# A change to a kernel

A Trainium2 kernel in raw Bass. Each change is traced through the code before it is run; then its result is given, and at the end why.

## The inputs

From the reference program:

~~~python
D_MODEL = 1024
BATCH = 1
SEQ = 256
DEPTH = 1
CHUNK = 64
Q_BLOCK = 128
SB_HEAD_DIM = 64
SB_HEADS = D_MODEL // 128
SB_WIDTH = SB_HEADS * SB_HEAD_DIM
SSM_WIDTH = D_MODEL // 2
SSM_GROUP = 16
SSM_GROUPS = SSM_WIDTH // SSM_GROUP
SSM_STATE = 64
N_MEM = 256
XA_HEADS = 4
XA_HEAD_DIM = D_MODEL // XA_HEADS
D_FF = 11 * D_MODEL // 4
CONV_WIDTH = 3
RMS_EPS = 1e-6
IN_WIDTH = 3 * SB_WIDTH + SSM_WIDTH + 2 * D_MODEL
DEPTH_2 = 2
GRID_W = 64
CTX_LEN = 256
N_MIXERS = 2
N_HEADS = 8
HEAD_DIM = D_MODEL // N_HEADS
N_GROUPS = 4
EXPERTS_PER_GROUP = 8
N_EXPERTS = N_GROUPS * EXPERTS_PER_GROUP
TOP_K = 2
D_EXPERT = D_MODEL // 2
MOE_BLOCK = 128
N_MOD = 6
EPS = 1e-6
_drawn_inputs = setup_inputs
def setup_inputs(seed=0):
    out = dict(first_inputs(seed))
    for name, value in second_inputs(seed + 1).items():
        if name != "x":
            out[name + "_2"] = value
    return out
def setup_inputs(seed=0):
    import zlib
    import numpy as np
    out = dict(_drawn_inputs(seed))
    spreads = {}
    factors = {'b_gate': 8.0,
     'ssm_a_re': 8.0,
     'ssm_b_re': 3.762,
     'ssm_b_im': 3.493,
     'ssm_c_re': 3.444,
     'ssm_c_im': 3.526,
     'ssm_b_glu': 8.0,
     'ffn_conv_b': 6.322,
     'ctx_2': 3.96,
     'c_ctx_2': 5.771,
     'ada_b_2': 2.747,
     'norm_mix_2': 3.159,
     'norm_ffn_2': 3.941,
     'onorm_a_2': 8.0}
    for name, (base, spread) in spreads.items():
        noise = np.random.default_rng([zlib.crc32(name.encode()), seed]).standard_normal(out[name].shape)
        drawn = base * np.exp(spread * noise) if base else spread * noise
        out[name] = jnp.asarray(drawn.astype(out[name].dtype))
    for name, factor in factors.items():
        out[name] = (out[name] * factor).astype(out[name].dtype)
    return out
~~~

## The kernel

This version passes the check below. Parts that the changes do not touch are left out, as marked.

~~~python
from contextlib import ExitStack
import concourse.bass as bass
from concourse import mybir
from concourse.alu_op_type import AluOpType as ALU
F32 = mybir.dt.float32
U32 = mybir.dt.uint32
I32 = mybir.dt.int32
ACT = mybir.ActivationFunctionType
AX = mybir.AxisListType
P = 128
T = 256
TT = T // P
D = 1024
KC = D // P
# ... lines 15 to 27 left out
FC = D_FF // P
NH = 8
N_EXP, N_GRP, E_GRP = 32, 4, 8
# ... lines 31 to 41 left out
    def __init__(self, sem, step=1):
        self.sem, self.step, self.count, self.base = sem, step, 0, 0
    def tick(self):
        self.count += self.step
        return self.step
    def at(self, k):
        return self.base + self.step * k
class Kit:
    def __init__(self, nc, ctx, io):
        self.nc, self.ctx, self.io = nc, ctx, io
# ... lines 52 to 56 left out
        self.slot, self.before, self.first_expert_tile = [], [], {}
# ... lines 58 to 65 left out
    def sb(self, name, shape, dt=F32, ctx=None):
        return (ctx or self.ctx).enter_context(self.nc.sbuf_tensor(self.unique(name), shape, dt))
    def ps(self, name, shape, ctx, dt=F32):
        return ctx.enter_context(self.nc.psum_tensor(self.unique(name), shape, dt))
    def counter(self, name, step=1):
        name = SHARED.get(name, name)
        if name not in self.counters:
            self.counters[name] = Counter(self.ctx.enter_context(self.nc.semaphore(name)), step)
        return self.counters[name]
# ... lines 75 to 94 left out
    def issue(self, sp, done, until=None):
        while self.issued < (len(self.tiles) if until is None else until):
            g = self.issued
            slot, before = self.slot[g], self.before[g]
            if before >= done or self.ring[slot] is None:
                break
            if before >= 0:
                sp.wait_ge(self.products.sem, self.done_at[before])
            for off, shape, src in self.tiles[g]:
                dst = self.ring[slot][:, off:off + shape[0] * shape[1]]
                if len(src.shape) == 3:
                    dst = dst.rearrange("p (a n) -> p a n", a=shape[0])
                sp.dma_start(dst, src).then_inc(self.landed[slot], 16)
            self.issued += 1
# ... lines 109 to 113 left out
    def col(self, name, i=0):
        return self.params[:, self.cols[name] + i:self.cols[name] + i + 1]
def rows_of(w, c0, n):
    return w.rearrange("(k p) n -> p k n", p=P)[:, :, c0:c0 + n]
def queue_columns(K, w, n_total, n=512):
    for c in range(0, n_total, n):
        K.queue((0, (w.shape[0] // P, n), rows_of(w, c, n)))
def vector_rows(K):
# ... lines 122 to 124 left out
    for n in ("norm_mix_pre", "norm_mix_post", "norm_xa_pre", "norm_xa_post", "norm_mem",
# ... lines 126 to 143 left out
def stage_setup(K):
    nc, io = K.nc, K.io
    rows = vector_rows(K)
    n_rows = sum(a.shape[0] for _, a in rows)
    n_tiles = -(-n_rows // P)
    K.cols, pieces, at = {}, [], 0
    for name, a in rows:
        K.cols[name] = at
        done = 0
        while done < a.shape[0]:
            n = min(a.shape[0] - done, P - at % P)
            pieces.append((at // P, at % P, n, a[done:done + n]))
            done, at = done + n, at + n
    K.params = K.sb("params", [P, n_tiles * P])
    K.ident = K.sb("ident", [P, P])
    K.ones = K.sb("ones", [P, P])
    K.incl = K.sb("incl", [P, 2, P])
    K.after = K.sb("after", [P, P])
    K.xT = K.sb("xT", [P, KC, T])
    K.hT = K.sb("hT", [P, KC, T])
    K.rstd = K.sb("rstd", [P, T])
    K.epsb = K.sb("epsb", [P, 1])
    K.mods = [K.sb(f"mods{l}", [P, 2, 6 * KC]) for l in range(2)]
# ... lines 167 to 176 stand in the diff
        def _(sp):
            sp.dma_start(x_rows[:, :, :], io["x"][0].rearrange("(a p) d -> p a d", p=P)).then_inc(x_loads.sem, x_loads.tick())
            for t, r, n, a in pieces[:n_sync]:
# ... lines 180 to 191 stand in the diff
            pool.memset(K.ident[:, :], 0.0).then_inc(made.sem, made.tick())
            pool.memset(K.ones[:, :], 1.0).then_inc(made.sem, made.tick())
            pool.memset(K.epsb[:, :], EPS).then_inc(made.sem, made.tick())
            pool.wait_ge(made.sem, made.at(4))
            pool.affine_select(out=K.ident[:, :], in_=K.ident[:, :], compare_op=ALU.not_equal, fill=1.0,
                                       base=0, pattern=[[-1, P]], channel_multiplier=1).then_inc(made.sem, made.tick())
            pool.affine_select(out=K.incl[:, 0, :], in_=K.ones[:, :], compare_op=ALU.is_ge, fill=0.0,
                                       base=0, pattern=[[1, P]], channel_multiplier=-1).then_inc(made.sem, made.tick())
            pool.affine_select(out=K.incl[:, 1, :], in_=K.ones[:, :], compare_op=ALU.is_ge, fill=0.0,
                                       base=0, pattern=[[-1, P]], channel_multiplier=1).then_inc(made.sem, made.tick())
            pool.affine_select(out=K.after[:, :], in_=K.ones[:, :], compare_op=ALU.is_gt, fill=0.0,
                                       base=0, pattern=[[-1, P]], channel_multiplier=1).then_inc(made.sem, made.tick())
        quads = TT * KC // 4
        @block.tensor
        def _(pe):
            pe.wait_ge(made.sem, made.at(5))
            pe.wait_ge(x_loads.sem, x_loads.at(1))
            for q in range(quads + -(-n_tiles // 4)):
                if q >= 2:
                    pe.wait_ge(moved.sem, moved.at(q - 1))
                if q == quads:
                    pe.wait_ge(loads.sem, loads.at(len(pieces)))
                n = 4 if q < quads else min(4, n_tiles - 4 * (q - quads))
                for j in range(n):
                    if q < quads:
                        a, c = divmod(4 * q + j, KC)
                        src = x_rows[:, a, c * P:(c + 1) * P]
                    else:
# ... lines 220 to 228 stand in the diff
                    a, c = divmod(4 * q, KC)
                    dst = K.xT[:, c:c + 4, a * P:(a + 1) * P]
# ... lines 231 to 236 stand in the diff
    def load(self, eng, dram):
        landed = self.K.counter("rows_landed", 16)
        eng.dma_start(self.rows, dram.rearrange("(a p) d -> p a d", p=P)).then_inc(landed.sem, landed.tick())
    def begin(self, st):
        K = self.K
        self.landed, self.turned, self.moved = K.counter("rows_landed", 16), K.counter("rows_turned"), K.counter("rows_moved")
        self.squared, self.summed, self.rooted, self.normed = (K.counter(n) for n in (
            "norm_squared", "norm_summed", "norm_rooted", "norm_scaled"))
        self.ps = K.ps("rows_ps", [P, 2, 512], st)
    def turn(self, pe):
        pe.wait_ge(self.landed.sem, self.landed.count)
        for q in range(TT * KC // 4):
            if q >= 2:
                pe.wait_ge(self.moved.sem, self.moved.at(q - 1))
            for j in range(4):
                a, c = divmod(4 * q + j, KC)
                mm = pe.transpose(self.ps[:, q % 2, j * P:(j + 1) * P], self.rows[:, a, c * P:(c + 1) * P], self.K.ident[:, :])
            mm.then_inc(self.turned.sem, self.turned.tick())
    def sum(self, pe):
        for c in range(KC):
            if c % 4 == 0:
                pe.wait_ge(self.squared.sem, self.squared.at(c // 4 + 1))
            mm = pe.matmul(self.ps[:, 0, 0:T], self.K.ones[:, :], self.dst[:, c, :], start=c == 0, stop=c == KC - 1)
        mm.then_inc(self.summed.sem, self.summed.tick())
    def square(self, act):
        act.wait_ge(self.moved.sem, self.moved.at(4))
        for i in range(2):
            act.activation(self.dst[:, 4 * i:4 * i + 4, :], self.raw[:, 4 * i:4 * i + 4, :], ACT.Square,
                           scale=D ** -0.5).then_inc(self.squared.sem, self.squared.tick())
    def root(self, act):
        act.wait_ge(self.summed.sem, self.summed.at(1))
        act.activation(self.K.rstd[:, :], self.ps[:, 0, 0:T], ACT.Sqrt, bias=self.K.epsb[:, :]).then_inc(self.rooted.sem, self.rooted.tick())
    def shift_rows(self, act):
        for c in range(KC):
            act.wait_ge(self.normed.sem, self.normed.at(c + 1))
            act.activation(self.dst[:, c, :], self.dst[:, c, :], ACT.Identity, bias=self.shift(c))
    def on_dve(self, dve):
        K = self.K
        own = K.own["dve"]
        for q in range(TT * KC // 4):
            dve.wait_ge(self.turned.sem, self.turned.at(q + 1))
            a, c = divmod(4 * q, KC)
            dve.tensor_copy(self.raw[:, c:c + 4, a * P:(a + 1) * P],
                            self.ps[:, q % 2, :].rearrange("p (a n) -> p a n", n=P)).then_inc(self.moved.sem, self.moved.tick())
        dve.wait_ge(self.moved.sem, self.moved.at(4))
        dve.wait_ge(self.rooted.sem, self.rooted.at(1))
        dve.reciprocal(K.rstd[:, :], K.rstd[:, :]).then_inc(own.sem, own.tick())
        dve.wait_ge(own.sem, own.count)
        for c in range(KC):
            dve.scalar_tensor_tensor(out=self.dst[:, c, :], in0=self.raw[:, c, :], scalar=self.gain(c), in1=K.rstd[:, :],
                                     op0=ALU.mult, op1=ALU.mult).then_inc(self.normed.sem, self.normed.tick())
def stage_norm(K, src, dst, gain, shift=None, residual=None, post=None):
    nc = K.nc
    squared, summed, rooted, normed = (K.counter(n) for n in ("norm_squared", "norm_summed", "norm_rooted", "norm_scaled"))
    own = K.own["dve"]
    halves = 2
    with K.stage() as st:
        sq = dst if residual is None and src is not dst else K.sb("norm_sq", [P, KC, T], ctx=st)
        tmp = dst if residual is None else sq
        ss = K.ps("norm_ss", [P, 512], st)
        block = st.enter_context(nc.Block())
        n = KC // halves
        @block.scalar
        def _(act):
            for i in range(halves):
                act.activation(sq[:, i * n:(i + 1) * n, :], src[:, i * n:(i + 1) * n, :], ACT.Square,
                                          scale=D ** -0.5).then_inc(squared.sem, squared.tick())
            act.wait_ge(summed.sem, summed.at(1))
            act.activation(K.rstd[:, :], ss[:, 0:T], ACT.Sqrt, bias=K.epsb[:, :]).then_inc(rooted.sem, rooted.tick())
            if shift is not None:
                for c in range(KC):
                    act.wait_ge(normed.sem, normed.at(c + 1))
                    act.activation(dst[:, c, :], tmp[:, c, :], ACT.Identity, bias=shift(c))
        @block.tensor
        def _(pe):
            for c in range(KC):
                if c % n == 0:
                    pe.wait_ge(squared.sem, squared.at(c // n + 1))
                mm = pe.matmul(ss[:, 0:T], K.ones[:, :], sq[:, c, :], start=c == 0, stop=c == KC - 1)
            mm.then_inc(summed.sem, summed.tick())
        @block.vector
        def _(dve):
            dve.wait_ge(rooted.sem, rooted.at(1))
            dve.reciprocal(K.rstd[:, :], K.rstd[:, :]).then_inc(own.sem, own.tick())
            dve.wait_ge(own.sem, own.count)
            for c in range(KC):
                dve.scalar_tensor_tensor(out=tmp[:, c, :], in0=src[:, c, :], scalar=gain(c), in1=K.rstd[:, :],
                                                   op0=ALU.mult, op1=ALU.mult).then_inc(normed.sem, normed.tick())
        if residual is not None:
            @block.gpsimd
            def _(pool):
                for c in range(KC):
                    pool.wait_ge(normed.sem, normed.at(c + 1))
                    pool.tensor_tensor(dst[:, c, :], tmp[:, c, :], residual[:, c, :], ALU.add)
def stage_renorm(K, y, post, dst, pre, shift=None, fill=None):
    nc = K.nc
    squared, summed, rooted, scaled, normed, added, added_last = (K.counter(n) for n in (
# ... lines 334 to 339 left out
    with K.stage() as st:
        ss = K.ps("norm_ss", [P, 2, 512], st)
        ps = K.ps("linear_ps", [P, 4, 512], st) if fill else None
# ... lines 343 to 345 left out
        def _(act):
# ... lines 347 to 349 left out
            for i in range(2):
                act.activation(dst[:, 4 * i:4 * i + 4, :], y[:, 4 * i:4 * i + 4, :], ACT.Square,
                               scale=D ** -0.5).then_inc(squared.sem, squared.tick())
            act.wait_ge(summed.sem, summed.at(1))
            act.activation(K.rstd[:, :], ss[:, 0, 0:T], ACT.Sqrt, bias=K.epsb[:, :]).then_inc(rooted.sem, rooted.tick())
            for i in range(4):
# ... lines 356 to 360 left out
                act.activation(pair(dst, i), pair(K.xT, i), ACT.Square, scale=D ** -0.5).then_inc(squared.sem, squared.tick())
# ... lines 362 to 364 left out
            act.activation(K.rstd[:, :], ss[:, 1, 0:T], ACT.Sqrt, bias=K.epsb[:, :]).then_inc(rooted.sem, rooted.tick())
# ... lines 366 to 371 left out
        def _(pe):
# ... lines 373 to 380 left out
            for c in range(KC):
                if c % 4 == 0:
                    pe.wait_ge(squared.sem, squared.at(c // 4 + 1))
# ... lines 384 to 387 left out
            for c in range(KC):
                if c % 2 == 0:
                    pe.wait_ge(squared.sem, squared.at(2 + c // 2 + 1))
# ... lines 391 to 395 left out
        def _(dve):
            dve.wait_ge(rooted.sem, rooted.at(1))
            dve.reciprocal(K.rstd[:, :], K.rstd[:, :]).then_inc(own.sem, own.tick())
            dve.wait_ge(own.sem, own.count)
            for c in range(KC):
                dve.scalar_tensor_tensor(out=y[:, c, :], in0=y[:, c, :], scalar=post(c), in1=K.rstd[:, :],
                                         op0=ALU.mult, op1=ALU.mult).then_inc(scaled.sem, scaled.tick())
            dve.wait_ge(scaled.sem, scaled.at(KC))
            for c in range(by_pool, KC):
                dve.tensor_tensor(K.xT[:, c, :], y[:, c, :], K.xT[:, c, :], ALU.add).then_inc(added_last.sem, added_last.tick())
            dve.wait_ge(rooted.sem, rooted.at(2))
            dve.reciprocal(K.rstd[:, :], K.rstd[:, :]).then_inc(own.sem, own.tick())
# ... lines 408 to 412 left out
        def _(pool):
            for c in range(by_pool):
                pool.wait_ge(scaled.sem, scaled.at(c + 1))
                pool.tensor_tensor(K.xT[:, c, :], y[:, c, :], K.xT[:, c, :], ALU.add).then_inc(added.sem, added.tick())
# ... lines 417 to 419 left out
    K.used = g0 + tiles
def linear_stage(K, src, n_chunks, evac, kc=KC, per_tile=4, n=T, beside=None, token_major=()):
# ... lines 422 to 427 left out
        ps = K.ps("linear_ps", [P, banks, 512], st)
# ... lines 429 to 468 left out
    K.used = g0 + tiles
def stage_stick_breaking(K, qT, kT, v, oT):
# ... lines 471 to 474 left out
    scores, scaled, size, soft, masked, sums, arg, weights, causal, mixed, stored = (K.counter(x) for x in names)
    with K.stage() as st:
# ... lines 477 to 490 left out
        def _(pe):
            def make_scores(i):
                if i >= 1:
                    pe.wait_ge(scaled.sem, scaled.at(i))
# ... lines 495 to 531 left out
        def _(act):
            own = K.own["act"]
            def softplus_part(i):
# ... lines 535 to 538 left out
                act.activation(zs[:, b], z_ps[:, :, 0:W], ACT.Copy, scale=SB_DIM ** -0.5).then_inc(scaled.sem, scaled.tick())
                act.wait_ge(scaled.sem, scaled.at(i + 1))
                act.activation(ab[:, b], zs[:, b], ACT.Abs).then_inc(own.sem, own.tick())
                act.wait_ge(own.sem, own.count)
                act.activation(ab[:, b], ab[:, b], ACT.Exp, scale=-1.0).then_inc(own.sem, own.tick())
                act.wait_ge(own.sem, own.count)
                act.activation(ab[:, b], ab[:, b], ACT.Ln, bias=1.0).then_inc(size.sem, size.tick())
# ... lines 546 to 628 left out
def ssm_params(K, S, st):
    io = K.io
    loads = K.counter("ssm_loads", 16)
    made, turned, moved, angle, waved = (K.counter(x) for x in ("ssm_made", "rows_turned", "rows_moved", "ssm_angle", "ssm_waved"))
# ... lines 633 to 642 left out
    ps = K.ps("ssm_ps", [P, 3, 512], st)
# ... lines 644 to 646 left out
    def first_turns(pe):
        pe.wait_ge(made.sem, made.at(1))
        pe.transpose(ps[:, 0, 0:ST], ldr[:, :], K.ident[0:ST, 0:ST]).then_inc(turned.sem, turned.tick())
# ... lines 650 to 654 left out
    def turn_b(pe):
        pe.wait_ge(made.sem, made.at(3))
        pe.wait_ge(moved.sem, moved.at(3))
# ... lines 658 to 663 left out
    def angles(act):
        act.wait_ge(made.sem, made.at(2))
        act.activation(v(CO), v(PC), ACT.Sin, scale=turn).then_inc(angle.sem, angle.tick())
        act.activation(v(SI), v(PH), ACT.Sin, scale=turn).then_inc(angle.sem, angle.tick())
    def sines(act):
        act.wait_ge(made.sem, made.at(4))
        act.activation(S["sin"][:, :, :], rot[:, :, :], ACT.Sin, scale=turn).then_inc(waved.sem, waved.tick())
    def cosines(act):
        act.wait_ge(made.sem, made.at(5))
        act.activation(S["cos"][:, :, :], rot[:, :, :], ACT.Sin, scale=turn).then_inc(waved.sem, waved.tick())
    def programs(block):
# ... lines 675 to 709 left out
        def _(dve):
# ... lines 711 to 715 left out
            dve.tensor_copy(v(T0), ps[:, 0, 0:ST]).then_inc(moved.sem, moved.tick())
            dve.wait_ge(moved.sem, moved.at(1))
            exact_exp(K, dve, v(DT), v(T0), v(T1), v(T2), ints[:, :])
            dve.wait_ge(turned.sem, turned.at(2))
            for j in range(2):
                dve.tensor_copy(S["cT"][:, j], ps[:, 1 + j, :].rearrange("p (b c) -> p b c", b=4)).then_inc(moved.sem, moved.tick())
# ... lines 722 to 753 left out
            dve.reciprocal(v(DEN), v(DEN)).then_inc(own.sem, own.tick())
# ... lines 755 to 791 left out
            for j in range(2):
                dve.tensor_copy(S["bT"][:, j], ps[:, 1 + j, :].rearrange("p (b c) -> p b c", b=4)).then_inc(moved.sem, moved.tick())
# ... lines 794 to 813 left out
def stage_ssm_scan(K, S, uT, yT):
# ... lines 815 to 817 left out
    with K.stage() as st:
# ... lines 819 to 905 left out
        def _(act):
            for i in range(ST):
                if i >= 2:
                    act.wait_ge(scanned.sem, scanned.at(i - 1))
                act.activation(rr[:, i % 2, :], S["cos"][:, i, :], ACT.Identity, scale=0.0, bias=S["r"][:, i:i + 1]).then_inc(spread.sem, spread.tick())
# ... lines 911 to 931 left out
    linear_stage(K, yT, 4, evac, kc=4, beside=lambda st: ({}, {}, programs))
# ... lines 933 to 938 left out
        ps = K.ps("merge_ps", [P, 4, 512], st)
# ... lines 940 to 968 left out
    K.used = g0 + 2
def stage_cross(K, qT, kT, v, oT):
# ... lines 971 to 974 left out
    scores, peak, probs, normed, turned, moved, mixed, stored = (K.counter(x) for x in (
        "xa_scores", "xa_peak", "xa_probs", "xa_normed", "rows_turned", "rows_moved", "xa_mixed", "xa_stored"))
    with K.stage() as st:
# ... lines 978 to 986 left out
        def _(pe):
# ... lines 988 to 996 left out
            for i in range(steps):
# ... lines 998 to 1001 left out
                if i >= 2:
                    pe.wait_ge(moved.sem, moved.at(i - 1))
# ... lines 1004 to 1006 left out
                if a == TT - 1:
                    pe.wait_ge(moved.sem, moved.at(i + 1))
# ... lines 1009 to 1017 left out
        def _(dve):
            own = K.own["dve"]
            for i in range(steps):
# ... lines 1021 to 1026 left out
                dve.reciprocal(sm[:, i:i + 1], sm[:, i:i + 1]).then_inc(own.sem, own.tick())
# ... lines 1028 to 1034 left out
        def _(act):
            for i in range(steps):
# ... lines 1037 to 1040 left out
                act.activation(p[:, i % 2, :], s_ps[:, i % 2, 0:T], ACT.Exp, bias=nm[:, i:i + 1],
                                        scale=dim ** -0.5, accum_out=sm[:, i:i + 1]).then_inc(probs.sem, probs.tick())
# ... lines 1043 to 1045 left out
                act.activation(pT[:, h % 2, :, a * P:(a + 1) * P],
                                        t_ps[:, i % 2, 0:T].rearrange("p (m q) -> p m q", m=TT), ACT.Copy).then_inc(moved.sem, moved.tick())
def stage_ffn_up(K, src, hid, context):
    nc = K.nc
    full, base, conved, gelued, made = K.products, K.counter("conv_base"), K.counter("conv_done"), K.counter("ffn_gelued"), K.counter("ffn_made")
    g0, per = K.used, 2
    with K.stage() as st:
        cv = K.sb("ffn_cv", [P, 2, 2, T], ctx=st)
        ps = K.ps("ffn_ps", [P, 4, 512], st)
# ... lines 1055 to 1070 left out
        def _(act):
            context.load(act, K.io["ctx_2"][0])
            for c in range(FC):
# ... lines 1074 to 1076 left out
                for j in range(2):
                    act.activation(cv[:, c % 2, j, :], ps[:, c % 4, j * T:(j + 1) * T], ACT.Identity,
                                           scale=K.col("ffn_conv_w2", j * FC + c), bias=K.col("ffn_conv_b", j * FC + c)).then_inc(base.sem, base.tick())
# ... lines 1080 to 1082 left out
        def _(dve):
            own = K.own["dve"]
            for c in range(FC):
                dve.wait_ge(base.sem, base.at(2 * c + 2))
                for lag in (1, 2):
                    for j in range(2):
                        out = cv[:, c % 2, j, lag:T]
                        ins = dve.scalar_tensor_tensor(out=out, in0=ps[:, c % 4, j * T:(j + 1) * T - lag],
                                                       scalar=K.col(f"ffn_conv_w{2 - lag}", j * FC + c), in1=out,
# ... lines 1092 to 1103 left out
        def _(sp):
            K.issue(sp, g0 + FC // per)
    K.used = g0 + FC // per
def stage_ffn_down(K, hid, dst, extra, context):
# ... lines 1108 to 1111 left out
    with K.stage() as st:
        ps = K.ps("down_ps", [P, KC // 2, 2, T], st)
# ... lines 1114 to 1130 left out
        def _(act):
            context.square(act)
            context.root(act)
            context.shift_rows(act)
            act.wait_ge(full.sem, full.at(FC))
            for c in range(0, KC, 2):
                act.activation(dst[:, c:c + 2, :], ps[:, c // 2, :, :], ACT.Copy).then_inc(taken.sem, taken.tick())
# ... lines 1138 to 1142 left out
        def _(sp):
            K.issue(sp, g0 + tiles)
    K.used = g0 + tiles
def copy_to(dst):
    return lambda act, t, j, ps: act.activation(dst[:, 4 * t + j, :], ps, ACT.Copy)
def queue_first_block(K):
    io = K.io
    queue_columns(K, io["w_in"][0], 4096)
    ada = [(l, c) for l in range(2) for c in range(0, 6 * D, 512)]
# ... lines 1152 to 1156 left out
    for n in ("w_branch_attn", "w_branch_ssm"):
        K.queue((0, (4, D), rows_of(io[n][0], 0, D)))
    queue_columns(K, io["w_out"][0], D)
    for n in ("xa_wk", "xa_wv", "xa_wq", "xa_wo"):
        queue_columns(K, io[n][0], D)
    for c in range(0, FC, 2):
        K.queue((0, (KC, 2 * P), rows_of(io["ffn_w_up"][0], c * P, 2 * P)),
                (2 * P * KC, (KC, 2 * P), rows_of(io["ffn_w_up"][0], D_FF + c * P, 2 * P)))
    for f in range(0, FC, 4):
        n = min(4, FC - f)
        K.queue((0, (n, D), io["ffn_w_down"][0][f * P:(f + n) * P].rearrange("(k p) n -> p k n", p=P)))
def first_block(K):
    gain = lambda name: (lambda c: K.col(name, c))
    with ExitStack() as K.part:
        proj = K.sb("proj", [P, 32, T], ctx=K.part)
        yT = K.sb("ssm_y", [P, 4, T], ctx=K.part)
        v = proj[:, 8:12, :].rearrange("p (a b) t -> p a (b t)", a=TT)
        ada_setup(K)
        with ExitStack() as banks:
            with ExitStack() as ssm:
# ... lines 1177 to 1183 stand in the diff
                    c = 4 * t + j
                    if c < 16:
                        return act.activation(proj[:, c, :], ps, ACT.Copy)
                    return act.activation(proj[:, c, :], ps, ACT.Sigmoid, bias=K.col("b_gate", c - 16))
                linear_stage(K, K.hT, 32, evac, token_major=(2,), beside=lambda st: ssm_params(K, S, st))
                K.ada["ps"], K.ada["t_ps"] = K.ps("ada_ps", [P, 512], banks), K.ps("ada_t", [P, 512], banks)
                stage_ssm_scan(K, S, proj[:, 12:16, :], yT)
            o_ssm = K.sb("o_ssm", [P, 4, T], ctx=K.part)
            o_attn = K.sb("o_attn", [P, 4, T], ctx=K.part)
            stage_glu(K, yT, o_ssm)
            stage_stick_breaking(K, proj[:, 0:4, :], proj[:, 4:8, :], v, o_attn)
            memT, turned_mem, kT, qT = (K.sb(n, [P, KC, T], ctx=K.part) for n in ("memT", "mem_turned", "xa_kT", "xa_qT"))
            values = K.sb("xa_v", [P, TT, D], ctx=K.part)
            mem = Rows(K, values[:, :, :], turned_mem, memT, gain("norm_mem"))
            stage_merge(K, o_attn, o_ssm, proj[:, 16:32, :], K.hT, mem)
            linear_stage(K, K.hT, KC, copy_to(proj), beside=lambda st: mem_beside(K, mem, st))
        stage_renorm(K, proj[:, 0:KC, :], gain("norm_mix_post"), K.hT, gain("norm_xa_pre"), fill=(memT, copy_to(kT)))
        linear_stage(K, memT, KC, lambda act, t, j, ps: act.activation(values[:, j, t * 512:(t + 1) * 512], ps, ACT.Copy),
                     token_major=(0, 1))
        linear_stage(K, K.hT, KC, copy_to(qT))
        stage_cross(K, qT, kT, values, K.hT)
        linear_stage(K, K.hT, KC, copy_to(qT))
        stage_renorm(K, qT, gain("norm_xa_post"), K.hT, gain("norm_ffn_pre"))
def mem_beside(K, mem, st):
# ... lines 1208 to 1214 left out
    return {0: mem.turn, 1: mem.sum}, {(0, 2): mem.square, (1, 2): mem.root}, programs
def first_block_ffn(K, extra, context, dst, pre, shift):
    gain = lambda name: (lambda c: K.col(name, c))
    with ExitStack() as K.part:
        hid = K.sb("ffn_hid", [P, FC, T], ctx=K.part)
        stage_ffn_up(K, K.hT, hid, context)
        stage_ffn_down(K, hid, K.hT, extra, context)
        stage_renorm(K, K.hT, gain("norm_ffn_post"), dst, pre, shift=shift)
def ada_setup(K):
    K.ada = {"row": K.sb("ada_row", [P, 512], ctx=K.part), "c": K.sb("ada_c", [P, KC, 62], ctx=K.part),
             "parts": K.sb("ada_parts", [P, 32], ctx=K.part)}
def ada_beside(K, first, n):
    full, free = K.products, K.counter("ada_free")
    row, c, parts, ps, t_ps = (K.ada[x] for x in ("row", "c", "parts", "ps", "t_ps"))
    tiles = t_ps[:, 0:2 * 4 * 2 * ADA].rearrange("p (i j r) -> p i j r", j=4, r=2)
    g0 = K.used
    K.used = g0 + n
# ... lines 1232 to 1248 left out
def ada_conditions(K, dve, act):
    silued, cleared = K.counter("ada_silued"), K.counter("ada_cleared")
    c, parts = K.ada["c"], K.ada["parts"]
    if dve:
        dve.memset(c[:, :, :], 0.0).then_inc(cleared.sem, cleared.tick())
        dve.tensor_reduce(parts[:, :], K.ident[:, :].rearrange("p (j r) -> p r j", j=4), AX.X,
# ... lines 1255 to 1277 left out
def stage_head_norm(K, S, t, n, scale, eps_scale=1.0, gain=None, times=None, refill=False, eps=None):
    nc = K.nc
    squared, summed, rooted, spread, scaled, done = (K.counter(x) for x in (
        "norm_squared", "norm_summed", "norm_rooted", "hn_spread", "norm_scaled", "hn_done"))
    inverted = K.counter("hn_inverted")
    with K.stage() as st:
        sq = K.sb("hn_sq", [P, 2, n], ctx=st)
        r = K.sb("hn_r", [NH, n], ctx=st)
        ps = K.ps("hn_ps", [P, 3, 512], st)
        block = st.enter_context(nc.Block())
        @block.scalar
        def _(act):
            for h in range(NH):
                if h >= 2:
                    act.wait_ge(summed.sem, summed.at(h - 1))
                act.activation(sq[:, h % 2, :], t[:, h, 0:n], ACT.Square, scale=eps_scale ** 0.5).then_inc(squared.sem, squared.tick())
            act.wait_ge(summed.sem, summed.at(NH if eps is None else NH + 1))
            act.activation(r[:, :], ps[0:NH, 0, 0:n], ACT.Sqrt,
                           bias=K.epsb[0:NH, :] if eps is None else 0.0).then_inc(rooted.sem, rooted.tick())
        @block.tensor
        def _(pe):
            for h in range(NH):
                pe.wait_ge(squared.sem, squared.at(h + 1))
# ... lines 1301 to 1308 left out
            pe.wait_ge(inverted.sem, inverted.at(1))
            for h in range(NH):
                if h >= 2:
                    pe.wait_ge(scaled.sem, scaled.at(h - 1))
                pe.matmul(ps[:, 1 + h % 2, 0:n], K.ident[0:NH, h:h + 1].broadcast_to([NH, P]), r[:, :], start=True, stop=True).then_inc(spread.sem, spread.tick())
        @block.vector
        def _(dve):
            dve.wait_ge(rooted.sem, rooted.at(1))
            dve.reciprocal(r[:, :], r[:, :]).then_inc(inverted.sem, inverted.tick())
            for h in range(NH):
                dve.wait_ge(spread.sem, spread.at(h + 1))
                dve.scalar_tensor_tensor(out=t[:, h, 0:n], in0=t[:, h, 0:n],
                                                   scalar=scale if gain is None else gain, in1=ps[:, 1 + h % 2, 0:n],
                                                   op0=ALU.mult, op1=ALU.mult).then_inc(scaled.sem, scaled.tick())
# ... lines 1323 to 1326 left out
        if times is not None:
            @block.gpsimd
            def _(pool):
                for h in range(NH):
                    pool.wait_ge(scaled.sem, scaled.at(h + 1))
                    pool.tensor_tensor(t[:, h, 0:n], t[:, h, 0:n], times[:, h, 0:n], ALU.mult).then_inc(done.sem, done.tick())
def delta_setup(K, S):
    loads, made = K.counter("delta_loads", 16), K.counter("delta_made")
# ... lines 1335 to 1357 left out
BLK = 32
# ... lines 1359 to 1388 left out
def solving(K, S, LT, XT, Y, B, tmp, side):
# ... lines 1390 to 1392 left out
    quads = [slice(BLK * b, BLK * b + BLK) for b in range(4)]
    flat = Y.rearrange("p i j -> p (i j)")
    def on_act(act, what, g, fresh):
        if what == "sort":
# ... lines 1397 to 1401 left out
            for r in quads:
                act.activation(mixed_tiles[r], LT[g][r, :, r], ACT.Copy).then_inc(dl["sorted"].sem, dl["sorted"].tick())
        elif what == "sorted":
            act.wait_ge(dl["turned_in"].sem, dl["turned_in"].at(g + 1))
            act.activation(mixed_tiles, B[:, :, :].rearrange("p i j -> p j i"), ACT.Copy,
                           scale=side[:, 1:2]).then_inc(dl["mixed"].sem, dl["mixed"].tick())
        elif what == "mix":
            last = 2 * (BLK - 1) if fresh == 0 else 2 * (BLK - 1 - fresh)
            act.wait_ge(dl["solved"].sem, dl["solved"].at(last if fresh else last * (g + 1)))
            act.activation(mixed_tiles, Y.rearrange("p i j -> p j i"), ACT.Copy,
                           scale=side[:, 1:2]).then_inc(dl["mixed"].sem, dl["mixed"].tick())
        elif what == "spread":
# ... lines 1414 to 1416 left out
            for r in quads:
                act.activation(XT[g][r, :, r], mixed_tiles[r], ACT.Copy).then_inc(dl["spread"].sem, dl["spread"].tick())
# ... lines 1419 to 1453 left out
def stage_delta_front(K, S, src, kT, v, qT, z):
# ... lines 1455 to 1466 left out
    with K.stage() as st:
# ... lines 1468 to 1475 left out
        ps = K.ps("dl_front", [P, 6, 512], st)
# ... lines 1477 to 1484 left out
        col = lambda t, d, tile, h: t[:, d, tile, h:h + 1]
        at = lambda d, h: 16 * d + 4 * (h % HG)
# ... lines 1487 to 1497 left out
        def _(pe):
            for what, h, k in front_schedule():
# ... lines 1500 to 1522 left out
                elif what == "size":
                    pe.wait_ge(dl["squared"].sem, dl["squared"].at(h + 1))
# ... lines 1525 to 1529 left out
                elif what == "front":
                    pe.wait_ge(dl["scaled"].sem, dl["scaled"].at(h // HG + 1))
# ... lines 1532 to 1558 left out
        def _(pool):
            pool.memset(XT[0][:, :, :], 0.0)
            for what, h, k in front_schedule():
                if what == "size":
# ... lines 1563 to 1566 left out
                    pool.tensor_tensor(sq[:, h % 2, 0:segs * T], dst[:, c, 0:segs * T], dst[:, c, 0:segs * T],
                                       ALU.mult).then_inc(dl["squared"].sem, dl["squared"].tick())
# ... lines 1569 to 1584 left out
        def _(act):
            for what, h, k in front_schedule():
                if what == "gates":
# ... lines 1588 to 1593 left out
                    act.activation(b[:, :], b[:, :], ACT.Exp, scale=-1.0).then_inc(dg["took"].sem, dg["took"].tick())
                    act.activation(S["rows"][:, 1, :], S["rows"][:, 1, :], ACT.Exp).then_inc(dg["size"].sem, dg["size"].tick())
                    act.wait_ge(dg["took"].sem, dg["took"].at(4))
                    act.activation(b[:, :], b[:, :], ACT.Ln, bias=1.0).then_inc(dg["size"].sem, dg["size"].tick())
# ... lines 1598 to 1602 left out
                elif what == "chunk":
# ... lines 1604 to 1611 left out
                    act.activation(cv[:, h % 2, 0:segs, :], seg, ACT.Copy, scale=K.col("conv_a1", taps + c)).then_inc(base.sem, base.tick())
                    act.wait_ge(conved.sem, conved.at(h + 1))
                    act.activation(to, cv[:, h % 2, 0:segs, :], ACT.Silu).then_inc(out.sem, out.tick())
                elif what == "sizes":
                    first, last = (0, 32) if h == 0 else (32, 48)
                    act.wait_ge(dl["sized"].sem, dl["sized"].at(KC + HG * (h + 1)))
                    act.activation(lnx[:, first:last], size_ps[:, first:last], ACT.Ln, bias=K.epsb[:, :]).then_inc(dl["logs"].sem, dl["logs"].tick())
                    act.wait_ge(dl["logs"].sem, dl["logs"].at(3 * h + 1))
                    if h:
                        act.wait_ge(dl["scaled"].sem, dl["scaled"].at(1))
                    act.activation(rk[:, :, :].rearrange("p t i -> p (t i)"), lnx[:, last - 16:last], ACT.Exp,
                                   scale=-0.5).then_inc(dl["logs"].sem, dl["logs"].tick())
# ... lines 1624 to 1636 left out
                elif what == "turn":
                    act.wait_ge(dl["turned"].sem, dl["turned"].at(h + 1))
                    act.activation(v[:, h, :], ps[:, 5, :], ACT.Copy).then_inc(dl["turned_moved"].sem, dl["turned_moved"].tick())
# ... lines 1640 to 1642 left out
        def _(dve):
# ... lines 1644 to 1648 left out
            for what, h, k in front_schedule():
# ... lines 1650 to 1684 left out
                elif what == "sizes":
# ... lines 1686 to 1698 left out
                    dve.scalar_tensor_tensor(out=S["nrk"][:, :, :, group], in0=S["negegc"][:, :, :, group], scalar=-1.0,
                                             in1=both(rk[:, :, :]), op0=ALU.mult, op1=ALU.mult).then_inc(dl["scaled"].sem, dl["scaled"].tick())
# ... lines 1701 to 1720 left out
    K.used = g0 + 8
# ... lines 1722 to 1754 left out
def stage_delta(K, S, qT, kT, v):
# ... lines 1756 to 1761 left out
    with K.stage() as st:
# ... lines 1763 to 1769 left out
        ps = K.ps("dl_ps", [P, 6, 512], st)
# ... lines 1771 to 1782 left out
        col = lambda t, d, tile, h: t[:, d, tile, h:h + 1]
        at = lambda d, h: 16 * d + 4 * (h % HG)
# ... lines 1785 to 1883 left out
        def _(act):
            act.wait_ge(K.own["pool"].sem, K.own["pool"].count)
            for what, h, k in delta_schedule():
                g = h // HG
                if what == "flip":
                    act.wait_ge(dl["flipped"].sem, dl["flipped"].at(2 * h + 1))
                    act.activation(XN[:, 0], flip_ps(0), ACT.Copy).then_inc(dl["fn0"].sem, dl["fn0"].tick())
# ... lines 1891 to 1900 left out
                elif what == "join" and k == 0:
# ... lines 1902 to 1905 left out
                    act.activation(XN[quad(2), 1, :, quad(3)], near_ps(1)[quad(2), :, :], ACT.Copy,
                                   scale=-1.0).then_inc(dl["low1"].sem, dl["low1"].tick())
                elif what == "keys":
                    act.wait_ge(dl["turned"].sem, dl["turned"].at(h + 1))
                    act.activation(kn[:, h % 2], keys_ps, ACT.Copy).then_inc(dl["keys"].sem, dl["keys"].tick())
# ... lines 1911 to 1919 left out
                elif what == "state" and k == 3:
                    act.wait_ge(dl["state"].sem, dl["state"].at(2 * (4 * h + 3) + 2))
                    act.activation(qT[:, h, :].rearrange("p (t n) -> p t n", t=TT), o_ps, ACT.Copy).then_inc(dl["o_taken"].sem, dl["o_taken"].tick())
# ... lines 1923 to 1961 left out
def grid_conv_beside(K, proj, cv):
    made, conved, free = K.counter("gc_made"), K.counter("conv_done"), K.counter("linear_free")
    def programs(block):
# ... lines 1965 to 1970 left out
        def _(dve):
            own = K.own["dve"]
            for c in range(KC):
                dve.wait_ge(made.sem, made.at(c + 1))
                u, o = proj[:, 2 * KC + c, :], cv[:, c, :]
                dve.tensor_scalar(o, u, K.col("conv_b1", c), None, ALU.mult).then_inc(own.sem, own.tick())
# ... lines 1977 to 1990 left out
def stage_moe_head(K, l, y, gate, gains, shift, R):
    nc = K.nc
    added, squared, scaled, weighed, full, sized, rooted, inverted, biased, moved_bias, rowed, shifted = (K.counter(x) for x in (
        "ada_added", "norm_squared", "norm_scaled", "rt_weighed", "rt_full", "norm_summed", "norm_rooted", "hn_inverted",
        "rt_biased", "rt_bias_moved", "rt_rowed", "rt_shifted"))
    tops, size, exps, chosen, counted, made = (K.counter(x) for x in (
        "rt_tops", "rt_size", "rt_exps", "rt_chosen", "rt_counted", "rt_made"))
    turned, moved = K.counter("rows_turned"), K.counter("rows_moved")
    NG = N_GRP + N_EXP
    with K.stage() as st:
        rw = K.routers[:, l]
        gain = lambda k: gains[:, k:k + 1]
# ... lines 2003 to 2006 left out
        root = K.sb("rt_root", [P, TT], ctx=st)
        bias = K.sb("rt_bias", [P, NG], ctx=st)
# ... lines 2009 to 2019 left out
        b_ps, n_ps, c_ps = small[:, 0:NG], small[:, 64:64 + TT], small[:, 128:128 + 3 * N_EXP]
# ... lines 2021 to 2023 left out
        quads = [divmod(4 * q, KC) for q in range(TT * KC // 4)]
# ... lines 2025 to 2031 left out
        def _(pool):
# ... lines 2033 to 2038 left out
            for q in (0, 1):
                pool.wait_ge(squared.sem, squared.at(2 * q + 2))
# ... lines 2041 to 2082 left out
        def _(act):
            for i in range(KC // 2):
                act.wait_ge(added.sem, added.at(2 * i + 2))
                act.activation(wide(i), K.xT[:, 2 * i:2 * i + 2, :], ACT.Square,
                               scale=D ** -0.5).then_inc(squared.sem, squared.tick())
# ... lines 2088 to 2212 left out
    step(dve.tensor_reduce(R["at"][:, :, :], where[:, :, 0:2, :], AX.X, ALU.add))
# ... lines 2214 to 2243 left out
    R["at"] = K.sb("route_at", [P, TT, 2], ctx=part)
# ... lines 2245 to 2424 left out
                    dve.tensor_scalar(pick[:, t, cols], iota[:, cols], R["at"][:, t, 0:1], None, ALU.is_equal).then_inc(own.sem, own.tick())
                dve.wait_ge(own.sem, own.count)
                for t in range(TT):
                    ins = dve.scalar_tensor_tensor(out=pick[:, t, cols], in0=iota[:, cols], scalar=R["at"][:, t, 1:2],
                                                   in1=pick[:, t, cols], op0=ALU.is_equal, op1=ALU.add)
# ... lines 2430 to 2470 left out
    K.used = g0 + 6 * pairs
def stage_experts_left(K, l, R, gate):
# ... lines 2473 to 2475 left out
    hT = K.hT
    loads, diag, spread, weights, gate_up, silued, gated, hidden, y_done, turned, moved = (
# ... lines 2478 to 2567 left out
def stage_output(K, out):
    nc = K.nc
    squared, summed, rooted, inverted, scaled = (K.counter(n) for n in (
# ... lines 2571 to 2573 left out
    with K.stage() as st:
        rows = K.sb("out_rows", [P, TT, D], ctx=st)
        sq = K.sb("out_sq", [P, KC, T], ctx=st)
        root = K.sb("out_root", [P, TT + 1], ctx=st)
        ps = K.ps("out_ps", [P, 4, 512], st)
        n_ps = K.ps("out_sizes", [P, 512], st)
# ... lines 2580 to 2582 left out
        def _(act):
            act.activation(root[:, TT:TT + 1], K.epsb[:, :], ACT.Sqrt)
            for i in range(KC // 2):
                act.activation(sq[:, 2 * i:2 * i + 2, :], K.xT[:, 2 * i:2 * i + 2, :], ACT.Square,
                               scale=D ** -0.5).then_inc(squared.sem, squared.tick())
# ... lines 2588 to 2590 left out
            for t in range(TT):
                act.wait_ge(turned.sem, turned.at(TT + t + 1))
                act.activation(rows[:, t, 512:1024], ps[:, 2 + t, :], ACT.Copy,
                               scale=root[:, t:t + 1]).then_inc(right_done.sem, right_done.tick())
# ... lines 2595 to 2639 left out
def second_block(K):
    mod = lambda l, v, i: (lambda c: K.mods[l][:, v, i * KC + c:i * KC + c + 1])
    gain = lambda l, v, i: (lambda c: K.gains[l][:, v, i, c:c + 1])
    K.routers = K.sb("routers", [P, 2, KC, N_GRP + N_EXP])
# ... lines 2644 to 2647 left out
        S = {n: K.sb("dn_" + n, [P, 2, 4, NH], ctx=part) for n in ("beta", "gc", "gl", "egl", "negegc", "ekd")}
# ... lines 2649 to 2670 left out
        stage_head_norm(K, S, qT, T, 1.0, eps_scale=1.0 / P, gain=K.col("onorm"), times=K.hT, refill=True, eps=S["eps"])
# ... lines 2672 to 2696 left out
        K = Kit(nc, ctx, io)
# ... lines 2698 to 2726 left out
~~~

## The check

Each version is built for the chip and then run in the instruction-level simulator with its race detector on. The run must end, and the outputs must be finite and agree with the reference within bounds. A version can fail by a data race, a semaphore race, a deadlock, NaN or inf, wrong values, a read of memory that it has not written, or a refusal by the build. The simulator fills memory that was never written with NaN and refuses most reads of bytes that still belong to an earlier tile.

## Change 1, to the kernel above

~~~diff
--- before.py
+++ after.py
@@ -167,10 +167,16 @@
     K.gains = [K.sb(f"gains{l}", [P, 2, 2, KC]) for l in range(2)]
     loads, x_loads, made = K.counter("setup_loads", 16), K.counter("setup_x", 16), K.counter("setup_made")
     turned, moved = K.counter("rows_turned"), K.counter("rows_moved")
+    squared, rooted, inverted, scaled, chunked = (K.counter(n) for n in (
+        "norm_squared", "norm_rooted", "hn_inverted", "norm_scaled", "rt_rowed"))
     with K.stage() as st:
         table = K.sb("param_rows", [P, n_tiles, P], ctx=st)
         x_rows = K.sb("x_rows", [P, TT, D], ctx=st)
+        n_rows = K.sb("x_normed", [P, TT, D], ctx=st)
+        root = K.sb("x_root", [P, TT + 1], ctx=st)
         ps = K.ps("setup_ps", [P, 2, 512], st)
+        n_ps = K.ps("setup_normed", [P, KC // 2, 2, T], st)
+        gain = lambda c: K.col("norm_mix_pre", c)
         block = st.enter_context(nc.Block())
         n_sync = len(pieces) // 2
         @block.sync
@@ -180,12 +186,27 @@
                 if t == n_tiles - 1:
                     sp.wait_ge(made.sem, made.at(1))
                 sp.dma_start(table[r:r + n, t, :], a).then_inc(loads.sem, loads.tick())
-            K.issue(sp, 0)
+            K.issue(sp, 0, until=2)
+        all_moved = TT * KC // 4 + -(-n_tiles // 4)
         @block.scalar
         def _(act):
             act.wait_ge(made.sem, made.at(1))
             for t, r, n, a in pieces[n_sync:]:
                 act.dma_start(table[r:r + n, t, :], a).then_inc(loads.sem, loads.tick())
+            act.wait_ge(made.sem, made.at(4))
+            act.activation(root[:, TT:TT + 1], K.epsb[:, :], ACT.Sqrt)
+            act.wait_ge(x_loads.sem, x_loads.at(1))
+            for t in range(TT):
+                act.activation(n_rows[:, t, :], x_rows[:, t, :], ACT.Square, scale=D ** -0.5,
+                               accum_out=root[:, t:t + 1]).then_inc(squared.sem, squared.tick())
+            act.wait_ge(squared.sem, squared.at(TT))
+            act.activation(root[:, 0:TT], root[:, 0:TT], ACT.Sqrt, bias=K.epsb[:, :]).then_inc(rooted.sem, rooted.tick())
+            act.wait_ge(inverted.sem, inverted.at(1))
+            act.activation(n_rows[:, 1, :], x_rows[:, 1, :], ACT.Copy, scale=root[:, 1:2]).then_inc(scaled.sem, scaled.tick())
+            act.wait_ge(moved.sem, moved.at(all_moved))
+            for c in range(1, KC, 2):
+                act.wait_ge(chunked.sem, chunked.at(c // 2 + 1))
+                act.activation(K.hT[:, c, :], n_ps[:, c // 2, 1, :], ACT.Copy, scale=gain(c))
         @block.gpsimd
         def _(pool):
             pool.memset(table[:, n_tiles - 1, :], 0.0).then_inc(made.sem, made.tick())
@@ -220,9 +241,20 @@
                         src = table[:, 4 * (q - quads) + j, :]
                     mm = pe.transpose(ps[:, q % 2, j * P:(j + 1) * P], src, K.ident[:, :])
                 mm.then_inc(turned.sem, turned.tick())
+            pe.wait_ge(scaled.sem, scaled.at(2))
+            for c in range(KC):
+                for t in range(TT):
+                    mm = pe.transpose(n_ps[:, c // 2, c % 2, t * P:(t + 1) * P], n_rows[:, t, c * P:(c + 1) * P], K.ident[:, :])
+                if c % 2:
+                    mm.then_inc(chunked.sem, chunked.tick())
         @block.vector
         def _(dve):
             for q in range(quads + -(-n_tiles // 4)):
+                if q == quads:
+                    dve.wait_ge(rooted.sem, rooted.at(1))
+                    dve.reciprocal(root[:, 0:TT], root[:, 0:TT]).then_inc(inverted.sem, inverted.tick())
+                    dve.wait_ge(inverted.sem, inverted.at(1))
+                    dve.tensor_scalar(n_rows[:, 0, :], x_rows[:, 0, :], root[:, 0:1], None, ALU.mult).then_inc(scaled.sem, scaled.tick())
                 dve.wait_ge(turned.sem, turned.at(q + 1))
                 n = 4 if q < quads else min(4, n_tiles - 4 * (q - quads))
                 if q < quads:
@@ -231,6 +263,10 @@
                 else:
                     dst = K.params[:, 4 * (q - quads) * P:(4 * (q - quads) + n) * P].rearrange("p (a n) -> p a n", n=P)
                 dve.tensor_copy(dst, ps[:, q % 2, 0:n * P].rearrange("p (a n) -> p a n", n=P)).then_inc(moved.sem, moved.tick())
+            dve.wait_ge(moved.sem, moved.at(all_moved))
+            for c in range(0, KC, 2):
+                dve.wait_ge(chunked.sem, chunked.at(c // 2 + 1))
+                dve.tensor_scalar(K.hT[:, c, :], n_ps[:, c // 2, 0, :], gain(c), None, ALU.mult)
 class Rows:
     def __init__(self, K, rows, raw, dst, gain, shift=None):
         self.K, self.rows, self.raw, self.dst, self.gain, self.shift = K, rows, raw, dst, gain, shift
@@ -1177,7 +1213,6 @@
                 S = {"sin": K.sb("ssm_sin", [P, ST, T], ctx=ssm), "cos": K.sb("ssm_cos", [P, ST, T], ctx=ssm),
                      "bT": K.sb("ssm_bT", [P, 2, 4, P], ctx=ssm), "cT": K.sb("ssm_cT", [P, 3, 4, P], ctx=ssm),
                      "r": K.sb("ssm_r", [P, ST], ctx=ssm)}
-                stage_norm(K, K.xT, K.hT, gain("norm_mix_pre"))
                 def evac(act, t, j, ps):
                     if t == 2:
                         return act.activation(v[:, j, :], ps, ACT.Copy)
~~~

### Trace

1. Hunks in order.
   - Setup takes five more counters: `norm_squared`, `norm_rooted`, `hn_inverted`, `norm_scaled`, `rt_rowed`.
   - It adds SBUF `x_normed` [128,2,1024] and `x_root` [128,3], PSUM `setup_normed` [128,4,2,256], and a `gain` lambda.
   - The sync queue issues weight tiles only `until=2`.
   - ScalarE gains a Sqrt on a spare column, two squares with `accum_out`, a root, a scaled copy of token tile 1 and four odd-chunk copies to `K.hT`.
   - TensorE gains 16 transposes.
   - VectorE gains a reciprocal, the scaling of token tile 0 and four even-chunk copies.
   - The first `stage_norm` call is removed.

2. Names and space. `n_rows` is rebound from an integer to a tensor. `n_tiles` is computed from the integer before that, and the printed later lines use only `n_tiles`. `x_normed` adds 8192 bytes per partition and `x_root` 12, in a stage where `proj` and the other first-block tensors are not yet allocated. In PSUM, `setup_ps` is 4096 bytes (2 banks) and `setup_normed` is 4*2*256*4 = 8192 bytes (4 banks), so 6 of 8 banks are used. Each `n_ps[:, k]` is 2048 bytes, one bank.

3. Could the new counters alias one another through `SHARED`? `stage_moe_head` uses all five names together with `rows_turned` in one stage, which needs them distinct. The `SHARED` table itself and the base handling in `K.stage` are left out.

4. ScalarE start. `made.at(4)` covers the table, ident, ones and epsb memsets. The later increments come after the Pool's own wait for 4, so the value 4 means all four are done. `K.epsb` is therefore written before the Sqrt reads it. That Sqrt writes column 2 only, and nothing reads the column. `x_loads.at(1)` = base+16 precedes the squares.

5. Squares. t=0 writes `n_rows[:,0,:]` and root column 0, then t=1 writes tile 1 and column 1. `squared` reaches 2, and the wait at 2 precedes the in-place Sqrt of columns 0:2. The scale D**-0.5 squared is 1/1024, so the accumulator holds the mean square, and Sqrt with bias eps gives the rms. The same-engine read after write is closed by the semaphore.

6. VectorE handoff. `quads` = 2*8//4 = 4. Trips q=0..3 copy x chunks. At q=4 it waits for `rooted` 1, takes the reciprocal, ticks `inverted`, waits for it, and reads `root[:, 0:1]`. Does it write `n_rows[:,0,:]` while a square is still writing there? ScalarE issued the root only after `squared` 2, so both squares have landed. Its read of `x_rows` is covered by ScalarE's load wait, which precedes `rooted`.

7. ScalarE's second part waits for `inverted` 1 and rewrites `n_rows[:,1,:]` with `scale=root[:, 1:2]`. The squares there are complete. The two engines touch different token tiles, and each ticks `scaled` once. TensorE waits for 2, the total of both, so no subset of increments can satisfy it.

8. Is there a cycle? TensorE at q=4 needs `moved.at(3)`, from VectorE's q=2 copy, and the parameter loads. VectorE at q=4 needs `rooted`, which depends only on memsets and x loads. ScalarE's parameter DMAs are issued ahead of its compute, after `made` 1. ScalarE then waits for `moved.at(all_moved)`, with `all_moved` = 4+ceil(n_tiles/4), exactly the number of VectorE copies. TensorE reaches its new transposes after its loop and needs only `scaled`. No wait points back.

9. Transposes. c=0 writes bank 0, half 0, columns 0:128 and 128:256; c=1 writes half 1 and ticks `chunked` to 1. c=3 gives 2 and c=7 gives 4. TensorE completes matmuls in order, so the tick on the last transpose covers the whole bank. `K.ident` is covered by `made.at(5)`. These are fp32 transposes to fp32 with disjoint outputs and no accumulation across them. TensorE never returns to a bank after its tick, so a reader of bank k meets no TensorE write there.

10. Evacuation. VectorE reads `n_ps[:, c // 2, 0, :]` for c=0,2,4,6, and ScalarE reads `n_ps[:, c // 2, 1, :]` for c=1,3,5,7. Both wait for the same `chunked` value: 1 for bank 0, 2 for bank 1, 4 for bank 3. Nothing orders the two reads of one bank. The Trainium skill's page on PSUM says ScalarE and VectorE reading one bank in the same quadrant at once also collide on the chip, even at disjoint columns. This is a real hardware hazard. The bytes are disjoint and both accesses are reads, so as a byte-level data race there is none. Whether the simulator's detector reports two reads of one bank is not shown.

11. Outputs. `K.hT[:, c, :]` is written once per chunk, even chunks by VectorE and odd by ScalarE, with tokens in order t*128. `gain(c)` reads `K.params`, and both engines wait for all `moved` increments first. A pointer scale with `ACT.Copy` is legal, since `stage_output` uses the same form. The value is x/rms*gain, as in the removed stage.

12. Removed stage. It also wrote `K.rstd`, but the printed code writes `K.rstd` by Sqrt before each read of it. It issued no weight tiles.

13. `until=2`. `issue` keeps `self.issued`, so a later call resumes at tile 2. Printed stages call `K.issue(sp, g0 + tiles)` with no `until`. The body of the first `linear_stage` is left out, but delaying these loads frees no slot early, and `landed` still ticks per piece.

14. Weighing. Ordering, counts, values, first writes and space all close. The riskiest new access is the shared-bank read pair of step 10. TensorE's writes are closed by `chunked.at(c // 2 + 1)`, but no line orders the two readers. If the check counts read against read in one bank, the failure would be a bank conflict. With disjoint bytes and no write involved, the forecast leans to a pass, with that doubt kept.

Verdict before the run: it passes the check (chance of passing: 64 in 100).

### Result

The version failed with a data race.

~~~text
PsumBankConflict: PSUM bank conflict (core 0): Activation READ(setup_normed) and the earlier DVE READ(setup_normed) both use PSUM bank 2, partitions 0-31, and nothing orders them: the earlier instruction is DVE instruction #9 and engine Activation is only synchronized with DVE instructions through #8.
Prior Instruction I-191 : DVE TensorScalarPtr wait:S[rt_rowed]>=1 out=[dt.float32@hT_set:[[2048, 128], [1, 256]]] in=[dt.float32@setup_normed_set:[[2048, 128], [1, 256]], dt.float32@params_set:[[640, 128], [1, 1]]] op0=AluOpType.mult reverse0=False op1=AluOpType.bypass reverse1=False apply_transpose=False is_tensor_scalar_addr=False is_scalar_tensor_tensor=False is_tensor_tensor_scan=False negate_second_output=False 
Current Instruction I-104 : ACT Activation wait:S[rt_rowed]>=1 out=[dt.float32@hT_set+256:[[2048, 128], [1, 256]]] in=[dt.float32@setup_normed_set+256:[[2048, 128], [1, 256]], 0, dt.float32@params_set+1:[[640, 128], [1, 1]], 0] func=ActivationFunctionType.Copy 
~~~

## Trying a fix

Step 10 found this. Bank 2 is `n_ps[:, 0]`, behind the two banks of `setup_ps`; I-191 is VectorE's `c=0`, I-104 ScalarE's `c=1` at offset 256. Giving each reader whole banks cures all four pairs without another wait.

~~~diff
--- before.py
+++ after.py
@@ -205,7 +205,7 @@
             act.activation(n_rows[:, 1, :], x_rows[:, 1, :], ACT.Copy, scale=root[:, 1:2]).then_inc(scaled.sem, scaled.tick())
             act.wait_ge(moved.sem, moved.at(all_moved))
-            for c in range(1, KC, 2):
+            for c in (2, 3, 6, 7):
                 act.wait_ge(chunked.sem, chunked.at(c // 2 + 1))
-                act.activation(K.hT[:, c, :], n_ps[:, c // 2, 1, :], ACT.Copy, scale=gain(c))
+                act.activation(K.hT[:, c, :], n_ps[:, c // 2, c % 2, :], ACT.Copy, scale=gain(c))
         @block.gpsimd
         def _(pool):
@@ -265,7 +265,7 @@
                 dve.tensor_copy(dst, ps[:, q % 2, 0:n * P].rearrange("p (a n) -> p a n", n=P)).then_inc(moved.sem, moved.tick())
             dve.wait_ge(moved.sem, moved.at(all_moved))
-            for c in range(0, KC, 2):
+            for c in (0, 1, 4, 5):
                 dve.wait_ge(chunked.sem, chunked.at(c // 2 + 1))
-                dve.tensor_scalar(K.hT[:, c, :], n_ps[:, c // 2, 0, :], gain(c), None, ALU.mult)
+                dve.tensor_scalar(K.hT[:, c, :], n_ps[:, c // 2, c % 2, :], gain(c), None, ALU.mult)
 class Rows:
     def __init__(self, K, rows, raw, dst, gain, shift=None):
~~~

VectorE now reads `n_ps` banks 0 and 2 and ScalarE banks 1 and 3, so no bank has two readers. Each chunk is still written once, and `chunked.at(c // 2 + 1)` still covers both halves of its bank. No counter, tick or allocation changes. The remaining doubt is a second fault behind the first, in the left-out handling of `until=2` or of the shared counters; a pass is likely. Chance of passing: 88 in 100.

The patched version passed the check.

The pass confirms that whole-bank ownership removes the conflict, and that neither `until=2` nor the shared counters hid a second fault from this check; the patched version was not run on a chip. The patch cures the fault and adds no order: each engine still copies four chunks. ScalarE's first copy now waits for `chunked` 2 instead of 1, and VectorE's last for 3 instead of 4. The printed lines show no other place to mend.

## Why change 1 failed

Two engines may not access one PSUM bank and quadrant unordered, reads against reads and disjoint columns included; the message and the Trainium skill's PSUM page both state this. Equal waits on `chunked` order each reader after TensorE, not against the other.

Before the change, VectorE alone evacuated `setup_ps`, and in `stage_norm` only ScalarE read `ss`, so in those two stages no bank had two readers.

A chip would be harmed when the reads overlap: that page reports `PSUM_COLLISION`, status 1004, and mostly wrong data for colliding readers. This kernel on a chip: not run.

The trace in hindsight. Step 10 wrote "Nothing orders the two reads of one bank" and cited the hardware collision. It then set this aside because "The bytes are disjoint and both accesses are reads", and called the detector's reach unknown. Step 14 turned that into a forecast of a pass. The assumption was that the race check works by bytes. With the PSUM rule covering read against read, the finding was complete.

Step 14's "Ordering, counts, values, first writes and space all close" contradicts step 10. The bank size in step 2 and TensorE's order in step 9 hold; the patched version leaves those lines unchanged and rests on both.

To carry over. When a change gives PSUM accesses to two of TensorE, ScalarE and VectorE, such as a split evacuation, compute the bank of each slice and require that the two engines use different banks (or quadrants) or are ordered by a wait. Disjoint columns and read-only access do not excuse a shared bank.
